# A change to a kernel

A Trainium2 kernel in raw Bass. Each change is traced through the code before it is run; then its result is given, and at the end why.

## The inputs

From the reference program:

~~~python
D_MODEL = 1024
BATCH = 1
SEQ = 256
DEPTH = 2
N_HEADS = 8
HEAD_DIM = D_MODEL // N_HEADS
ROT_DIM = HEAD_DIM // 4
ROPE_THETA = 500000.0
D_FF = ((8 * D_MODEL // 3 + 255) // 256) * 256
MOBA_BLOCK = 256
MOBA_TOPK = 3
MOBA_Q_CHUNK = 64
SB_Q_BLOCK = 128
N_A_LAYERS = DEPTH // 2
N_B_LAYERS = DEPTH - N_A_LAYERS
DEEPNORM_ALPHA = (2.0 * DEPTH) ** 0.25
DEEPNORM_BETA = (8.0 * DEPTH) ** -0.25
LN_EPS = 1e-5
N_SUB = 3
NEG_INF = -1e30
kernel_name = 'yoco_moba_stickbreak_macaron_deepnorm_adaln'
_drawn_inputs = setup_inputs
def setup_inputs(seed: int = 0) -> dict:
    key = jax.random.key(seed)
    ks = jax.random.split(key, 14)
    d, f = D_MODEL, D_FF
    nrm = jax.random.normal
    return {
        'x': nrm(ks[0], (BATCH, SEQ, d), jnp.float32),
        'c': nrm(ks[1], (BATCH, d), jnp.float32),
        'w_ada': nrm(ks[2], (DEPTH, d, 3 * N_SUB * d), jnp.float32) * (0.1 * d ** -0.5),
        'b_ada': nrm(ks[3], (DEPTH, 3 * N_SUB * d), jnp.float32) * 0.01,
        'ln_g': 1.0 + 0.02 * nrm(ks[4], (DEPTH, N_SUB, d), jnp.float32),
        'ln_b': 0.02 * nrm(ks[5], (DEPTH, N_SUB, d), jnp.float32),
        'w_ffn_in': nrm(ks[6], (DEPTH, 2, d, 2 * f), jnp.float32) * d ** -0.5,
        'w_ffn_out': nrm(ks[7], (DEPTH, 2, f, d), jnp.float32) * (f ** -0.5 * DEEPNORM_BETA),
        'w_qkv_a': nrm(ks[8], (N_A_LAYERS, d, 3 * d), jnp.float32) * d ** -0.5,
        'w_q_b': nrm(ks[9], (N_B_LAYERS, d, d), jnp.float32) * d ** -0.5,
        'w_kv_ada': nrm(ks[10], (d, 2 * d), jnp.float32) * (0.1 * d ** -0.5),
        'b_kv_ada': nrm(ks[11], (2 * d,), jnp.float32) * 0.01,
        'w_kv_b': nrm(ks[12], (d, 2 * d), jnp.float32) * d ** -0.5,
        'w_o': nrm(ks[13], (DEPTH, d, d), jnp.float32) * (d ** -0.5 * DEEPNORM_BETA),
    }
def setup_inputs(seed=0):
    import zlib
    import numpy as np
    out = dict(_drawn_inputs(seed))
    spreads = {}
    factors = {'b_ada': 8.0, 'b_kv_ada': 8.0}
    for name, (base, spread) in spreads.items():
        noise = np.random.default_rng([zlib.crc32(name.encode()), seed]).standard_normal(out[name].shape)
        drawn = base * np.exp(spread * noise) if base else spread * noise
        out[name] = __import__('jax').numpy.asarray(drawn.astype(out[name].dtype))
    for name, factor in factors.items():
        out[name] = (out[name] * factor).astype(out[name].dtype)
    return out
~~~

## The kernel

This version passes the check below. Parts that the changes do not touch are left out, as marked.

~~~python
from contextlib import ExitStack
import numpy as np
import concourse.bass as bass
from concourse import mybir
F32 = mybir.dt.float32
F32R = mybir.dt.float32r
BF16 = mybir.dt.bfloat16
ACT = mybir.ActivationFunctionType
ALU = mybir.AluOpType
AX = mybir.AxisListType
P = 128
D = 1024
SEQ = 256
KT = D // P
TT = SEQ // P
HEADS = 8
DH = D // HEADS
ROT = DH // 4
DFF = 2816
STEPS = DFF // 256
LOOPS = (STEPS - 3) // 2
DEPTH = 2
ALPHA = (2.0 * DEPTH) ** 0.25
EPS = 1e-5
SCALE = DH ** -0.5
CH = 2048
RAW = 6
STAGED = 8
SPL = 3
MODS = 9
FFN_CHUNKS = 3 * STEPS
N_FFN = [0] * 4
N_FFN[0] = 0
N_QKV = N_FFN[0] + FFN_CHUNKS
N_WO = [N_QKV + 12, 0]
N_FFN[1] = N_WO[0] + 4
N_KV = N_FFN[1] + FFN_CHUNKS
N_FFN[2] = N_KV + 8
N_Q = N_FFN[2] + FFN_CHUNKS
N_WO[1] = N_Q + 4
N_FFN[3] = N_WO[1] + 4
N_ALL = N_FFN[3] + FFN_CHUNKS
KV = 2
ORDER = [(0, 0), (0, 1), (0, 3), (0, 4), (0, 6), (0, 7), (0, 2), (0, 5),
         (KV, 0), (KV, 1), (1, 0), (1, 1), (0, 8),
         (1, 3), (1, 4), (1, 6), (1, 7), (1, 2), (1, 5), (1, 8)]
UNITS = len(ORDER)
BIAS_AT = [{0: 0, KV: MODS, 1: MODS + 2}[layer] + j for layer, j in ORDER]
def unit(layer, j):
    return ORDER.index((layer, j))
H_OF = [(unit(0, 0), unit(0, 1), None),
        (unit(0, 3), unit(0, 4), 0),
        (unit(0, 6), unit(0, 7), 1),
        (unit(KV, 0), unit(KV, 1), 2),
        (unit(1, 0), unit(1, 1), None),
        (unit(1, 3), unit(1, 4), 3),
        (unit(1, 6), unit(1, 7), 4)]
GATE_OF = [unit(0, 2), unit(0, 5), unit(0, 8), unit(1, 2), unit(1, 5), unit(1, 8)]
def kept(u):
    return sum(v not in GATE_OF for v in range(u + 1))
FIRST_UNIT = [unit(0, 3), unit(KV, 0), unit(1, 3), None]
START_PRODUCTS = (24, 24)
WAIT_PRODUCTS = (13, 6)
GATE_W = [0.5, 1.0, 0.5, 0.5, 1.0, 0.5]
C_ID, C_TRI, C_CAUSAL, C_STRICT, C_KEEP, C_COS, C_SIN, C_ROT = (
    0, 128, 256, 384, 512, 640, 896, 1152)
C_ALL = 1280
NORM_OF_FFN = [0, 2, 3, 5]
LAST_CHUNK = [N_FFN[0] + FFN_CHUNKS - 1, N_WO[0] + 3, N_FFN[1] + FFN_CHUNKS - 1,
              N_FFN[2] + FFN_CHUNKS - 1, N_WO[1] + 3, N_FFN[3] + FFN_CHUNKS - 1]
H_OF_FFN = [0, 2, 4, 6]
def build(nc, x, c, w_ada, b_ada, ln_g, ln_b, w_ffn_in, w_ffn_out, w_qkv_a, w_q_b,
          w_kv_ada, b_kv_ada, w_kv_b, w_o, consts, out):
    ctx = ExitStack()
    with ctx:
        def sb(name, shape, dt=F32):
            return ctx.enter_context(nc.sbuf_tensor(name, shape, dt))
        def sem(name):
            return ctx.enter_context(nc.semaphore(name))
        raw = sb("raw", [P, RAW, CH])
        w_hi = sb("w_hi", [P, SPL, CH], F32R)
        w_lo = sb("w_lo", [P, SPL, CH], F32R)
        ada = sb("ada", [P, 2, 2, 1024])
        acc = sb("acc", [P, 1024])
        bias0 = sb("bias0", [P, 1024])
        x_sb = sb("x_sb", [P, TT, D])
        hT_hi = sb("hT_hi", [P, KT, SEQ], F32R)
# ... lines 88 to 97 left out
        v_sb = sb("v_sb", [P, TT, D])
        cst = sb("cst", [P, C_ALL])
        modT = sb("modT", [P, UNITS, KT])
        coef = sb("coef", [P, len(H_OF), 2, KT])
        rowsT = sb("rowsT", [P, 256])
# ... lines 103 to 118 left out
        acc0 = tmp[:, 512:1536]
        ident = cst[:, C_ID:C_ID + P]
        tri = cst[:, C_TRI:C_TRI + P]
        causal = cst[:, C_CAUSAL:C_CAUSAL + P]
        strict = cst[:, C_STRICT:C_STRICT + P]
        keep = cst[:, C_KEEP:C_KEEP + P]
        ident_b, causal_b, strict_b = (masks[:, i, :] for i in range(3))
        cos_t = cst[0:ROT, C_COS:C_COS + SEQ]
        sin_t = cst[0:ROT, C_SIN:C_SIN + SEQ]
        rot_m = cst[0:ROT, C_ROT:C_ROT + P]
        silu_t = tmp[:, 0:512].rearrange("p (j t) -> p j t", j=2)
        a_full = tmp[:, 512:1024].rearrange("p (j t) -> p j t", j=2)
# ... lines 131 to 136 left out
        psum = ctx.enter_context(nc.psum_tensor("psum", [P, 8, 512], F32))
# ... lines 138 to 143 left out
        start_bank = [y[2:4], y[0:2]]
        raw_in = [sem(f"raw_in{i}") for i in range(RAW)]
        w_hi_ready = sem("w_hi_ready")
        w_lo_ready = sem("w_lo_ready")
        w_used = sem("w_used")
        ada_in = [sem(f"ada_in{i}") for i in range(2)]
        staged_in = [sem(f"staged_in{i}") for i in range(3)]
        bias_in = sem("bias_in")
        acc_steps = sem("acc_steps")
        unit_out = sem("unit_out")
        mod_ready = sem("mod_ready")
        second_half_kept = sem("second_half_kept")
        masks_ready = sem("masks_ready")
        cst_in = sem("cst_in")
        x_in = sem("x_in")
        c_in = sem("c_in")
        rows_in = sem("rows_in")
        set_up = sem("set_up")
        cond_ready = sem("cond_ready")
        rows_turned = sem("rows_turned")
# ... lines 164 to 181 left out
        sd_ready = sem("sd_ready")
        xn_ready = sem("xn_ready")
        centre_done = sem("centre_done")
        x_scaled_done = sem("x_scaled_done")
        x_ready = sem("x_ready")
        out_done = sem("out_done")
        proj_kept = sem("proj_kept")
        rot_ready = sem("rot_ready")
        rope_done = sem("rope_done")
        score_ready = sem("score_ready")
        nmax_ready = sem("nmax_ready")
        exp_done = sem("exp_done")
        prob_ready = sem("prob_ready")
        probT_ready = sem("probT_ready")
        probT_kept = sem("probT_kept")
        pv_ready = sem("pv_ready")
        yT_hi_ready = sem("yT_hi_ready")
        yT_lo_ready = sem("yT_lo_ready")
        z_ready = sem("z_ready")
        abs_done = sem("abs_done")
        expn_done = sem("expn_done")
        ln1p_done = sem("ln1p_done")
        keepsum_ready = sem("keepsum_ready")
        stick_ready = sem("stick_ready")
        weight_ready = sem("weight_ready")
        def bank_of(i):
            return start_bank if i == 0 else tr_bank
        block = ctx.enter_context(nc.Block())
        def rows_by_tile(w):
            return w.rearrange("(k p) n -> p k n", p=P)
        def ada_view(w):
            return w.rearrange("(p k) n -> p k n", k=8)
        def columns_chunk(w, start):
            return [rows_by_tile(w)[:, half * 4:half * 4 + 4, bass.ds(start, 256)] for half in range(2)]
        def inner_chunk(w, start):
            return [rows_by_tile(w)[:, :, bass.ds(start + half * DFF, P)] for half in range(2)]
        def rows_chunk(w, start):
            return [rows_by_tile(w[bass.ds(start + half * P, P), :]) for half in range(2)]
        def staged(m):
            if m < RAW:
                return raw[:, m, :].rearrange("p (k n) -> p k n", k=2), raw_in[m]
            return ada[:, m % 2, :, :], staged_in[m % 2]
        PROJ = ([(N_QKV + i, w_qkv_a[0], 256 * i) for i in range(12)],
                [(N_KV + i, w_kv_b, 256 * i) for i in range(8)],
                [(N_Q + i, w_q_b[0], 256 * i) for i in range(4)])
        @block.sync
        def _(sp):
            def load(n, halves, at=None):
                if at is not None or n >= RAW:
                    sp.wait_ge(w_lo_ready, n - RAW + 1 if at is None else at + (n - RAW + 1))
                else:
                    sp.wait_ge(acc_steps, 2 * n + 2)
                for half, src in enumerate(halves):
                    dst = raw[:, n % RAW, half * (CH // 2):(half + 1) * (CH // 2)]
                    sp.dma_start(dst.rearrange("p (k n) -> p k n", n=src.shape[2]), src).then_inc(raw_in[n % RAW], 16)
            def load_step(w_in, w_out, n, s, b=None):
                at, c = (None, 0) if b is None else (6 * b, 512 * b)
                load(n + 3 * s - 1, inner_chunk(w_in, c + 256 * s), at)
                load(n + 3 * s, inner_chunk(w_in, c + (256 * s + P)), at)
                load(n + 3 * s + 1, rows_chunk(w_out, c + 256 * (s - 1)), at)
            def load_ffn(f):
                w_in, w_out, n = w_ffn_in[f // 2, f % 2], w_ffn_out[f // 2, f % 2], N_FFN[f]
                load(n, inner_chunk(w_in, 0))
                load(n + 1, inner_chunk(w_in, P))
                peeled = 2 if f == 0 else 0
                for s in range(1, 1 + peeled):
                    load_step(w_in, w_out, n, s)
                if f == 0:
                    sp.dma_start(cst[:, P:], consts[:, P:]).then_inc(cst_in, 16)
                with sp.Fori(0, (STEPS - 1 - peeled) // 2) as b:
                    for s in (1 + peeled, 2 + peeled):
                        load_step(w_in, w_out, n, s, b)
                load(n + FFN_CHUNKS - 1, rows_chunk(w_out, DFF - 256))
            def load_wo(layer):
                for j in range(4):
                    load(N_WO[layer] + j, rows_chunk(w_o[layer], 256 * j))
            sp.dma_start(cond[:, :], c.rearrange("a (p k) -> p (a k)", k=8)).then_inc(c_in, 16)
            for m in range(STAGED):
                dst, landed = staged(m)
                src = ada_view(w_ada[0])[:, 2 * (m % 4):2 * (m % 4) + 2, D * (m // 4):D * (m // 4 + 1)]
                if m < STAGED - 1:
                    sp.dma_start(dst, src).then_inc(landed, 16)
                else:
                    sp.dma_start(dst[:, 0, :], src[:, 0, :]).then_inc(landed, 16)
                    sp.dma_start(dst[:, 1, :], src[:, 1, :]).then_inc(staged_in[2], 16)
                if m == 3:
                    sp.dma_start(cst[:, 0:P], consts[:, 0:P]).then_inc(cst_in, 16)
            for t in range(TT):
                sp.dma_start(x_sb[:, t, :], x[0, t * P:(t + 1) * P, :]).then_inc(x_in, 16)
            load_ffn(0)
            for n, w, at in PROJ[0]:
                load(n, columns_chunk(w, at))
            load_wo(0)
            load_ffn(1)
            for n, w, at in PROJ[1]:
                load(n, columns_chunk(w, at))
            load_ffn(2)
            for n, w, at in PROJ[2]:
                load(n, columns_chunk(w, at))
            load_wo(1)
            load_ffn(3)
            for t in range(TT):
                for half in range(2):
                    sp.wait_ge(x_ready, 2 * 5 + 2 * t + half + 1)
                    cols = slice(half * (D // 2), (half + 1) * (D // 2))
                    sp.dma_start(out[0, t * P:(t + 1) * P, cols], x_sb[:, t, cols]).then_inc(out_done, 16)
            sp.wait_ge(out_done, 64)
        @block.gpsimd
        def _(pool):
            def load_unit(u):
                layer, j = ORDER[u]
                w, b = (w_kv_ada, b_kv_ada) if layer == KV else (w_ada[layer], b_ada[layer])
                if u in GATE_OF:
                    g = GATE_OF.index(u)
                    if g:
                        pool.wait_ge(acc_steps, 8 * GATE_OF[g - 1] + 1)
                    else:
                        pool.wait_ge(set_up, 1)
                    pool.dma_start(bias0[0:1, :], b[j * D:(j + 1) * D].rearrange("(a n) -> a n", a=1))\
                        .then_inc(bias_in, 16)
                for q in range(4):
                    pool.wait_ge(acc_steps, 8 * u + 2 * q - 2)
                    pool.dma_start(ada[:, q % 2, :, :],
                                   ada_view(w)[:, 2 * q:2 * q + 2, j * D:(j + 1) * D])\
                        .then_inc(ada_in[q % 2], 16)
            for u in range(STAGED // 4, UNITS):
                load_unit(u)
        @block.scalar
        def _(act):
            def split_hi(n, at=0, turn=0):
                act.wait_ge(raw_in[n % RAW], 32 * (n // RAW + 1) + 16 + 32 * turn)
                if n >= SPL:
                    act.wait_ge(w_used, n + at - SPL + 1)
                nc.scalar.activation(w_hi[:, n % SPL, :], raw[:, n % RAW, :], ACT.Copy).then_inc(w_hi_ready, 1)
            def silu(f, n, s, t, at=0):
                act.wait_ge(w_used, (n + 3 * s - 1 if s else n) + t + 1 + at)
                nc.scalar.activation(silu_t[:, t, :], gu[t][:, 0:SEQ], ACT.Silu).then_inc(silu_ready, 1)
            def inner_hi(f, s, t, turn=0):
                act.wait_ge(a_ready, 2 * STEPS * f + 2 * s + t + 1 + 4 * turn)
                nc.scalar.activation(a_hi[:, s % 2, t, :], a_full[:, t, :], ACT.Copy).then_inc(a_hi_ready, 1)
            def ffn_step(f, n, s, at=0, turn=0):
                for t in range(2):
                    silu(f, n, s, t, at)
                    split_hi(n + 3 * s + 2 + t, at, turn)
                    inner_hi(f, s, t, turn)
                split_hi(n + 3 * s + 4, at, turn)
            def ffn(f):
                first_unit = FIRST_UNIT[f]
                n = N_FFN[f]
                ffn_step(f, n, 0)
                with act.Fori(0, LOOPS) as b:
                    for s in (1, 2):
                        ffn_step(f, n, s, at=6 * b, turn=b)
                    if first_unit is not None:
                        keep_unit(b + first_unit)
                load_ln_rows(NORM_OF_FFN[f])
                ffn_step(f, n, STEPS - 2)
                s = STEPS - 1
                silu(f, n, s, 0)
                split_hi(n + 3 * s + 2)
                inner_hi(f, s, 0)
                silu(f, n, s, 1)
                if f < 3:
                    split_hi(n + 3 * s + 3)
                inner_hi(f, s, 1)
                nc.scalar.preload_act_table(ACT.Sqrt)
                keep_gate(NORM_OF_FFN[f])
            def keep_unit(u, tiles=KT):
                act.wait_ge(unit_out, u + 1)
                for k in range(tiles):
                    src = misc[k // 4][:, (k % 4) * P:(k % 4 + 1) * P]
                    last = nc.scalar.activation(src, src, ACT.Copy,
                                                accum_out=modT[:, bass.ds(u, 1), k:k + 1].rearrange("p a k -> p (a k)"))
                last.then_inc(mod_ready, 1)
            def load_ln_rows(i):
                if i:
                    act.wait_ge(x_ready, 2 * i)
                act.dma_start(g_row[:, :], ln_g[i // 3, i % 3, :].partition_broadcast(P)).then_inc(ln_row_in, 16)
                act.dma_start(b_row[:, :], ln_b[i // 3, i % 3, :].partition_broadcast(P)).then_inc(ln_row_in, 16)
            def keep_gate(i):
                act.wait_ge(unit_out, GATE_OF[i] + 1)
                nc.scalar.activation(gate[:, :], misc2, ACT.Copy, scale=-GATE_W[i], bias=GATE_W[i])\
                  .then_inc(gate_ready, 1)
            def h_modulate(i, t, hi_too=False):
                act.wait_ge(turned, 4 * i + 2 * t + 1)
                act.wait_ge(coef_ready, i + 1)
                for k in range(KT // 2):
                    last = nc.scalar.activation(h_fulls[t][:, k, :], bank_of(i)[t][0][:, k * P:(k + 1) * P], ACT.Identity,
                                                scale=coef[:, i, 0, k:k + 1], bias=coef[:, i, 1, k:k + 1])
                    if t == 1 and k % 2 == 1:
                        last.then_inc(h_act, 1)
                        if hi_too:
# ... lines 374 to 379 left out
            def h_hi(i, t):
                if t == 1:
                    for pair in range(4):
                        h_hi_pair(i, pair)
                    return
                act.wait_ge(h_act, 3 * i + 1)
                nc.scalar.activation(hT_hi[:, 0:4, 0:P], h_fulls[0][:, 0:4, :], ACT.Copy).then_inc(h_hi_ready, 1)
                act.wait_ge(h_dve, 3 * i + 1)
                nc.scalar.activation(hT_hi[:, 4:8, 0:P], h_fulls[0][:, 4:8, :], ACT.Copy).then_inc(h_hi_ready, 1)
            def h_hi_pair(i, pair):
                act.wait_ge(h_act if pair < 2 else h_dve, 3 * i + 2 + pair % 2)
                k = 2 * pair
                nc.scalar.activation(hT_hi[:, k:k + 2, P:SEQ], h_fulls[1][:, k:k + 2, :], ACT.Copy)\
                  .then_inc(h_hi_ready, 1)
            def deviation(i, t):
                act.wait_ge(mean_ready, 2 * i + t + 1)
                nc.scalar.activation(y_tok[t], z[:, t, :], ACT.Square, bias=nmean[:, t:t + 1],
                                     accum_out=sq[:, t:t + 1]).then_inc(sq_ready, 1)
                act.wait_ge(sq_ready, 2 * i + t + 1)
                nc.scalar.activation(sd[:, t:t + 1], sq[:, t:t + 1], ACT.Sqrt, scale=1.0 / D, bias=eps_t[:, 0:1])\
                  .then_inc(sd_ready, 1)
            def norm(i, h, last_chunk):
                deviation(i, 0)
                h_modulate(h, 0)
                deviation(i, 1)
                h_hi(h, 0)
                h_modulate(h, 1, hi_too=True)
                split_hi(last_chunk + 2)
            def keep_yT(layer, h):
                act.wait_ge(pv_ready, HEADS * layer + h + 1)
                nc.scalar.activation(hT_hi[:, h, :], gu[h % 2][:, 0:SEQ], ACT.Copy).then_inc(yT_hi_ready, 1)
            nc.scalar.preload_act_table(ACT.Silu)
            for r, w in enumerate((ln_g, ln_b)):
                act.dma_start(tmp[0:48, r * P:(r + 1) * P], w.rearrange("l s (k p) -> (l s k) p", p=P))\
                   .then_inc(rows_in, 16)
            for block_, row, b, first, rows in ((0, 0, b_ada[0], 0, 72), (0, 72, b_kv_ada, 0, 8),
                                                (1, 0, b_kv_ada, 8, 8), (1, 8, b_ada[1], 0, 72)):
                act.dma_start(tmp[row:row + rows, (2 + block_) * P:(3 + block_) * P],
                              b.rearrange("(k p) -> k p", p=P)[first:first + rows, :]).then_inc(rows_in, 16)
# ... lines 419 to 430 left out
            norm(0, 1, LAST_CHUNK[0])
            n = N_QKV
            for i in range(8):
                split_hi(n + i + 2)
# ... lines 435 to 442 left out
            def keep_v(i):
                act.wait_ge(w_used, n + 8 + i + 1)
                nc.scalar.activation(v_sb[:, :, 256 * i:256 * i + 256],
                                     gu[i % 2].rearrange("p (t n) -> p t n", t=2), ACT.Copy).then_inc(proj_kept, 1)
            def soft_exp(h):
                act.wait_ge(nmax_ready, h + 1)
                if h >= 2:
                    act.wait_ge(probT_ready, h - 1)
                nc.scalar.activation(prob[:, h % 2, 0:P], y[h % 2][:, 0:P], ACT.Exp, scale=SCALE,
                                     bias=nmx[:, h, 0:1], accum_out=rs[:, h, 0:1])
                nc.scalar.activation(prob[:, h % 2, P:384], y[h % 2][:, P:384], ACT.Exp, scale=SCALE,
                                     bias=nmx[:, h, 1:2], accum_out=rs[:, h, 1:2]).then_inc(exp_done, 1)
            def keep_probT(h):
                act.wait_ge(probT_ready, h + 1)
                nc.scalar.activation(qT[:, h, :], y[2 + h % 2][:, 0:SEQ], ACT.Copy)
                nc.scalar.activation(kT[:, h, 0:P], y[2 + h % 2][:, SEQ:384], ACT.Copy).then_inc(probT_kept, 1)
# ... lines 459 to 467 left out
            keep_gate(1)
            split_hi(N_WO[0] + 2)
            keep_yT(0, 4)
            keep_yT(0, 5)
            split_hi(N_WO[0] + 3)
            keep_yT(0, 6)
            keep_yT(0, 7)
            split_hi(N_WO[0] + 4)
            nc.scalar.preload_act_table(ACT.Sqrt)
            norm(1, 2, LAST_CHUNK[1])
# ... lines 478 to 481 left out
            for i in range(8):
# ... lines 483 to 492 left out
                if i < 4:
                    nc.scalar.activation(kT[:, 2 * i:2 * i + 2, :], gu[i % 2].rearrange("p (h t) -> p h t", h=2),
                                         ACT.Copy).then_inc(proj_kept, 1)
                else:
                    nc.scalar.activation(v_sb[:, :, 256 * (i - 4):256 * (i - 4) + 256],
                                         gu[i % 2].rearrange("p (t n) -> p t n", t=2), ACT.Copy)\
# ... lines 499 to 502 left out
            nc.scalar.preload_act_table_set("natural_log_exp_and_others")
            n = N_Q
            def stick_logs(h):
                act.wait_ge(z_ready, h + 1)
                if h >= 4:
                    act.wait_ge(pv_ready, HEADS + h - 3)
                nc.scalar.activation(stick[:, h % 4, :], y[h % 4][:, 0:384], ACT.Abs).then_inc(abs_done, 1)
                act.wait_ge(abs_done, h + 1)
                nc.scalar.activation(stick[:, h % 4, :], stick[:, h % 4, :], ACT.Exp, scale=-1.0).then_inc(expn_done, 1)
                act.wait_ge(expn_done, h + 1)
                nc.scalar.activation(stick[:, h % 4, :], stick[:, h % 4, :], ACT.Ln, bias=1.0).then_inc(ln1p_done, 1)
            def stick_weights(h):
                act.wait_ge(stick_ready, h + 1)
                nc.scalar.activation(stick[:, h % 4, :], y[h % 4][:, 0:384], ACT.Exp).then_inc(weight_ready, 1)
# ... lines 517 to 528 left out
            for h in range(2, HEADS + 3):
# ... lines 530 to 535 left out
                if h == HEADS:
                    split_hi(N_WO[1] + 1)
                if h == HEADS + 2:
                    split_hi(N_WO[1] + 2)
# ... lines 540 to 549 left out
        def _(dve):
            steps = [0]
            def own(instruction):
                steps[0] += 1
                instruction.then_inc(dve_step, 1)
                dve.wait_ge(dve_step, steps[0])
            def split_lo(n, at=0):
                dve.wait_ge(w_hi_ready, n + at + 1)
                nc.vector.tensor_tensor(w_lo[:, n % SPL, :], raw[:, n % RAW, :], w_hi[:, n % SPL, :].bitcast(F32),
                                        ALU.subtract).then_inc(w_lo_ready, 1)
            def accumulate(u, q, gate_i=None):
                sums = acc[:, :]
                if isinstance(u, int) and u < STAGED // 4:
# ... lines 563 to 566 left out
                else:
                    src = ada[:, q % 2, :, :]
                    dve.wait_ge(ada_in[q % 2], 32 * u + (16 * (q // 2) + 16 - 8 * STAGED))
                    if q == 0:
                        dve.wait_ge(unit_out, u)
                for r in range(2):
# ... lines 573 to 575 left out
                    if q == 0 and r == 0:
                        if gate_i is None:
                            nc.vector.tensor_scalar(sums, src[:, r, :], factor, None, ALU.mult).then_inc(acc_steps, 1)
                            continue
                        dve.wait_ge(bias_in, 16 * gate_i + 16)
                        base = bias0[:, :]
                    else:
                        dve.wait_ge(acc_steps, 8 * u + 2 * q + r)
                        base = sums
                    nc.vector.scalar_tensor_tensor(out=sums, in0=src[:, r, :], scalar=factor, in1=base,
                                                   op0=ALU.mult, op1=ALU.add).then_inc(acc_steps, 1)
            def coefficients(i):
                shift, scale, norm_i = H_OF[i]
# ... lines 589 to 603 left out
            def inner(f, s, t, turn=0):
                dve.wait_ge(silu_ready, 2 * STEPS * f + 2 * s + t + 1 + 4 * turn)
                nc.vector.tensor_tensor(a_full[:, t, :], gu[t][:, SEQ:2 * SEQ], silu_t[:, t, :], ALU.mult)\
                  .then_inc(a_ready, 1)
            def inner_lo(f, s, t, turn=0):
                dve.wait_ge(a_hi_ready, 2 * STEPS * f + 2 * s + t + 1 + 4 * turn)
                nc.vector.tensor_tensor(a_lo[:, s % 2, t, :], a_full[:, t, :], a_hi[:, s % 2, t, :].bitcast(F32),
                                        ALU.subtract).then_inc(a_lo_ready, 1)
            def ffn_step(f, n, s, at=0, turn=0, u=None, parts=((), (), ()), gate_i=None):
                for t in range(2):
                    inner(f, s, t, turn)
                    for q in parts[t]:
                        accumulate(u, q, gate_i)
                    split_lo(n + 3 * s + 2 + t, at)
                    inner_lo(f, s, t, turn)
                for q in parts[2]:
                    accumulate(u, q, gate_i)
                split_lo(n + 3 * s + 4, at)
# ... lines 622 to 659 left out
            def h_lo_half(i, half):
                dve.wait_ge(h_hi_ready, 6 * i + half + 1)
                nc.vector.tensor_tensor(hT_lo[:, 4 * half:4 * half + 4, 0:P],
                                        h_fulls[0][:, 4 * half:4 * half + 4, :],
                                        hT_hi[:, 4 * half:4 * half + 4, 0:P].bitcast(F32),
                                        ALU.subtract).then_inc(h_lo_ready, 1)
            def h_lo_pair(i, pair):
                dve.wait_ge(h_hi_ready, 6 * i + 2 + pair + 1)
                k = 2 * pair
                nc.vector.tensor_tensor(hT_lo[:, k:k + 2, P:SEQ], h_fulls[1][:, k:k + 2, :],
                                        hT_hi[:, k:k + 2, P:SEQ].bitcast(F32), ALU.subtract).then_inc(h_lo_ready, 1)
            def residual(t, c0, width, part):
                cols = slice(c0, c0 + width)
                own(nc.vector.tensor_tensor(z[:, t, cols], y_tok[t][:, cols], gate[:, cols], ALU.mult))
                own(nc.vector.scalar_tensor_tensor(out=z[:, t, cols], in0=x_sb[:, t, cols], scalar=ALPHA,
                                                   in1=z[:, t, cols], op0=ALU.mult, op1=ALU.add,
                                                   accum_out=total[:, part:part + 1]))
            def residual_first(i):
                dve.wait_ge(gate_ready, i + 1)
                dve.wait_ge(y_ready, 2 * i + 1)
                residual(0, 0, D, 0)
                nc.vector.tensor_scalar(nmean[:, 0:1], total[:, 0:1], -1.0 / D, None, ALU.mult).then_inc(mean_ready, 1)
                dve.wait_ge(y_ready, 2 * i + 2)
                residual(1, 0, D // 2, 1)
            def residual_second(i):
                dve.wait_ge(w_used, LAST_CHUNK[i] + 1)
                residual(1, D // 2, D // 2, 2)
                nc.vector.tensor_scalar(nmean[:, 1:2], total[:, 1:2], total[:, 2:3], -1.0 / D, ALU.add, ALU.mult)\
                  .then_inc(mean_ready, 1)
            def normalise(i, t):
                dve.wait_ge(sd_ready, 2 * i + t + 1)
                own(nc.vector.reciprocal(rstd[:, t:t + 1], sd[:, t:t + 1]))
                for half in range(2):
                    part = z[:, t, half * (D // 2):(half + 1) * (D // 2)]
                    nc.vector.tensor_scalar(part, part, nmean[:, t:t + 1], rstd[:, t:t + 1],
                                            ALU.add, ALU.mult).then_inc(xn_ready, 1)
            def x_scaled(i, t):
                dve.wait_ge(ln_row_in, 32 * (i + 1))
                dve.wait_ge(xn_ready, 4 * i + 2 * t + 2)
                nc.vector.tensor_tensor(x_sb[:, t, :], z[:, t, :], g_row[:, :], ALU.mult).then_inc(x_scaled_done, 1)
            def x_shifted(i, t):
                dve.wait_ge(x_scaled_done, 2 * i + t + 1)
                nc.vector.tensor_tensor(x_sb[:, t, :], x_sb[:, t, :], b_row[:, :], ALU.add).then_inc(x_ready, 1)
# ... lines 703 to 715 left out
            def last_norm(i):
                def centred(t):
                    nc.vector.scalar_tensor_tensor(out=x_sb[:, t, :], in0=z[:, t, :], scalar=nmean[:, t:t + 1],
                                                   in1=g_row[:, :], op0=ALU.add, op1=ALU.mult).then_inc(centre_done, 1)
                def scaled(t):
                    dve.wait_ge(sd_ready, 2 * i + t + 1)
                    own(nc.vector.reciprocal(rstd[:, t:t + 1], sd[:, t:t + 1]))
                    dve.wait_ge(centre_done, t + 1)
                    for half in range(2):
                        cols = slice(half * (D // 2), (half + 1) * (D // 2))
                        nc.vector.scalar_tensor_tensor(out=x_sb[:, t, cols], in0=x_sb[:, t, cols],
                                                       scalar=rstd[:, t:t + 1], in1=b_row[:, cols],
                                                       op0=ALU.mult, op1=ALU.add).then_inc(x_ready, 1)
# ... lines 729 to 736 left out
                scaled(1)
            def keep_yT(layer, h):
                dve.wait_ge(yT_hi_ready, HEADS * layer + h + 1)
                nc.vector.tensor_tensor(hT_lo[:, h, :], gu[h % 2][:, 0:SEQ], hT_hi[:, h, :].bitcast(F32),
                                        ALU.subtract).then_inc(yT_lo_ready, 1)
            def keep_second_half(u):
                dve.wait_ge(unit_out, u + 1)
                nc.vector.reduce_sum(modT[:, u, KT // 2:KT], misc[1].rearrange("p (k n) -> p k n", n=P), AX.X)\
                  .then_inc(second_half_kept, 1)
            nc.vector.memset(eps_t[:, :], EPS)
            nc.vector.memset(neg_ones[:, :], -1.0)
            nc.vector.memset(zeros[:, :], 0.0)
            nc.vector.memset(bias0[:, :], 0.0).then_inc(set_up, 1)
            dve.wait_ge(cond_ready, 1)
            for u in range(2):
# ... lines 752 to 771 left out
            def rope(i):
                side = (qT, kT)[i // 4][0:ROT, 2 * (i % 4):2 * (i % 4) + 2, :]
                two = [ROT, 2, SEQ]
                dve.wait_ge(rot_ready, i + 1)
                if i:
                    dve.wait_ge(rope_done, i)
                own(nc.vector.tensor_tensor(rope_t.rearrange("p (h t) -> p h t", h=2),
                                            misc[i % 2][0:ROT, :].rearrange("p (h t) -> p h t", h=2),
                                            sin_t.unsqueeze(1).to_broadcast(two), ALU.mult))
                own(nc.vector.tensor_tensor(side, side, cos_t.unsqueeze(1).to_broadcast(two), ALU.mult))
                nc.vector.tensor_tensor(side, side, rope_t.rearrange("p (h t) -> p h t", h=2), ALU.add)\
                  .then_inc(rope_done, 1)
            for i in range(8):
# ... lines 785 to 787 left out
                if i == 0:
                    dve.wait_ge(cst_in, 32)
                    for m, mask in enumerate((ident, causal, strict)):
                        last = nc.vector.tensor_copy(masks[:, m, :], mask)
# ... lines 792 to 794 left out
            def soft_max(h):
                dve.wait_ge(score_ready, h + 1)
                nc.vector.reduce_max(mx[:, h, 0:1], y[h % 2][:, 0:P], AX.X)
                own(nc.vector.reduce_max(mx[:, h, 1:2], y[h % 2][:, P:384], AX.X))
                nc.vector.tensor_scalar(nmx[:, h, :], mx[:, h, :], -SCALE, None, ALU.mult).then_inc(nmax_ready, 1)
            def soft_scale(h):
                dve.wait_ge(exp_done, h + 1)
                own(nc.vector.reciprocal(rinv[:, h, :], rs[:, h, :]))
                nc.vector.tensor_scalar(prob[:, h % 2, 0:P], prob[:, h % 2, 0:P], rinv[:, h, 0:1], None, ALU.mult)
                nc.vector.tensor_scalar(prob[:, h % 2, P:384], prob[:, h % 2, P:384], rinv[:, h, 1:2], None,
                                        ALU.mult).then_inc(prob_ready, 1)
# ... lines 806 to 844 left out
            def stick_sums(h):
                dve.wait_ge(ln1p_done, h + 1)
                if h >= 2:
                    dve.wait_ge(stick_ready, h - 1)
                own(nc.vector.scalar_tensor_tensor(out=sp_t[:, h % 2, :], in0=y[h % 4][:, 0:384], scalar=0.0,
                                                   in1=stick[:, h % 4, :], op0=ALU.max, op1=ALU.add))
                nc.vector.tensor_tensor(sp_t[:, h % 2, 0:P], sp_t[:, h % 2, 0:P], keep, ALU.mult)
                nc.vector.tensor_tensor(sp_t[:, h % 2, SEQ:384], sp_t[:, h % 2, SEQ:384], keep, ALU.mult)\
                  .then_inc(keepsum_ready, 1)
# ... lines 854 to 872 left out
        def _(pe):
            def three(dst, stat, mov, start, stop):
                (s_hi, s_lo), (m_hi, m_lo) = stat, mov
                nc.tensor.matmul(dst, s_hi, m_hi, start=start, stop=False)
                nc.tensor.matmul(dst, s_hi, m_lo, start=False, stop=False)
                return nc.tensor.matmul(dst, s_lo, m_hi, start=False, stop=stop)
            def w_cols(n, k, j, inner):
                at, width = (j * 1024 + k * P if inner else k * 256 + j * P), P
                return w_hi[:, n % SPL, at:at + width], w_lo[:, n % SPL, at:at + width]
            def w_wide(n, k):
                at = k * 256
                return w_hi[:, n % SPL, at:at + 256], w_lo[:, n % SPL, at:at + 256]
            def w_rows(n, j, half):
                at = j * 1024 + half * 512
                return w_hi[:, n % SPL, at:at + 512], w_lo[:, n % SPL, at:at + 512]
            def h_all(k):
                return hT_hi[:, k, :], hT_lo[:, k, :]
            def h_tok(k, t):
                return hT_hi[:, k, t * P:(t + 1) * P], hT_lo[:, k, t * P:(t + 1) * P]
            def turn_tile(src, t, ready=None, banks=tr_bank):
                for k in range(KT):
                    if ready and k % 4 == 0:
                        pe.wait_ge(ready[0], ready[1] + k // 4)
                    last = nc.tensor.transpose(banks[t][k // 4][:, (k % 4) * P:(k % 4 + 1) * P],
                                               src[:, t, k * P:(k + 1) * P], ident)
                    if k % 4 == 3:
                        last.then_inc(turned, 1)
            def turn_unit(u, sums=acc):
                pe.wait_ge(acc_steps, 8 * u + 8)
                for k in range(KT):
                    last = nc.tensor.transpose(misc[k // 4][:, (k % 4) * P:(k % 4 + 1) * P],
                                               sums[:, k * P:(k + 1) * P], ident)
                last.then_inc(unit_out, 1)
            def spread_gate(i):
                pe.wait_ge(acc_steps, 8 * GATE_OF[i] + 8)
                for half in range(2):
                    last = nc.tensor.matmul(misc[half], neg_ones[:, :], acc[:, half * 512:(half + 1) * 512],
                                            start=True, stop=True)
                last.then_inc(unit_out, 1)
            def columns_out(n, dst, inner=False, at=0, h=None):
                pe.wait_ge(w_lo_ready, n + at + 1)
                for j in range(2):
                    for k in range(KT):
                        if h is not None and j == 0 and k % 2 == 0:
                            pe.wait_ge(h_lo_ready, 6 * h + (2, 3, 5, 6)[k // 2])
                        last = three(dst[:, j * SEQ:(j + 1) * SEQ], w_cols(n, k, j, inner), h_all(k),
                                     k == 0, k == KT - 1)
                last.then_inc(w_used, 1)
            def tokens_out(n, dst, signal_first=False):
                pe.wait_ge(w_lo_ready, n + 1)
                for t in range(TT):
                    for k in range(KT):
                        last = three(dst[:, t * 256:(t + 1) * 256], h_tok(k, t), w_wide(n, k),
                                     k == 0, k == KT - 1)
                    if t == 0 and signal_first:
                        last.then_inc(kv_tile_done, 1)
                last.then_inc(w_used, 1)
            def clear(bank):
                nc.tensor.matmul(bank, zeros[:, 0:P], zeros[:, :], start=True, stop=False)
            def stay_busy(times):
                for _ in range(times):
                    nc.tensor.matmul(gu[0], zeros[:, 0:P], zeros[:, :], start=True, stop=True)
            def first_pair(n, h, src, ready, inner=False):
                if src is not None:
                    for t in range(TT):
                        turn_tile(src, t, ready(t))
                        if inner and t == 1:
                            clear(y[2])
                            clear(y[3])
                        stay_busy(WAIT_PRODUCTS[t] - (2 if inner and t == 1 else 0))
                for c in range(2):
                    if c == 1 and n == N_FFN[2]:
                        pe.wait_ge(proj_kept, 20)
                    columns_out(n + c, gu[c], inner, h=None if c else h)
            def add_rows(n, operand, t, first=False, last=False, halves=(0, 1)):
                for j in range(2):
                    hi, lo = operand(j, t)
                    for half in halves:
                        m = w_rows(n, j, half)
                        dst = y[2 * t + half]
                        nc.tensor.matmul(dst, hi, m[0], start=first and j == 0, stop=False)
                        nc.tensor.matmul(dst, hi, m[1], start=False, stop=False)
                        end = nc.tensor.matmul(dst, lo, m[0], start=False, stop=last and j == 1)
                return end
            def last_pair(n, operands, waits):
                for c in range(2):
                    pe.wait_ge(w_lo_ready, n + c + 1)
                    pe.wait_ge(*waits[c])
                    end = add_rows(n + c, operands[c], 0, last=c == 1)
# ... lines 962 to 969 left out
            def in_tile(f, n, s, t, at=0, turn=0):
                pe.wait_ge(a_ready, 2 * STEPS * f + 2 * s + t - 1 + 4 * turn)
                columns_out(n + 3 * s - 1 + t, gu[t], inner=True, at=at)
            def inner(s):
                return lambda j, t: (a_hi[:, s % 2, j, t * P:(t + 1) * P], a_lo[:, s % 2, j, t * P:(t + 1) * P])
            def inner_done(f, s, turn=0):
                return a_lo_ready, 2 * STEPS * f + 2 * s + 2 + 4 * turn
            def ffn_out(f, n, s, at=0, turn=0):
                pe.wait_ge(*inner_done(f, s, turn))
                pe.wait_ge(w_lo_ready, n + 3 * s + 4 + at + 1)
                add_rows(n + 3 * s + 4, inner(s), 0)
                add_rows(n + 3 * s + 4, inner(s), 1).then_inc(w_used, 1)
            def ffn(f, src, ready):
# ... lines 983 to 996 left out
                for t in range(2):
                    in_tile(f, n, STEPS - 1, t)
                pe.wait_ge(mod_ready, kept(GATE_OF[NORM_OF_FFN[f]]))
                spread_gate(NORM_OF_FFN[f])
                last_pair(n + FFN_CHUNKS - 2, (inner(STEPS - 2), inner(STEPS - 1)),
                          (inner_done(f, STEPS - 2), inner_done(f, STEPS - 1)))
            def normed(i):
                return lambda t: (xn_ready, 4 * i + 2 * t + 1)
            def weigh_values(layer, h, first, second):
                if layer == 0:
                    pe.wait_ge(probT_kept, h + 1)
                if h >= 2:
                    pe.wait_ge(yT_lo_ready, HEADS * layer + h - 1)
                nc.tensor.matmul(gu[h % 2][:, 0:SEQ], v_sb[:, 0, h * DH:(h + 1) * DH], first, start=True, stop=False)
                nc.tensor.matmul(gu[h % 2][:, P:SEQ], v_sb[:, 1, h * DH:(h + 1) * DH], second, start=False, stop=True)\
                  .then_inc(pv_ready, 1)
            def heads_pair(j):
                return lambda jj, t: h_tok(2 * j + jj, t)
            def output_rows(layer, j):
                pe.wait_ge(yT_lo_ready, HEADS * layer + 2 * j + 2)
                pe.wait_ge(w_lo_ready, N_WO[layer] + j + 1)
                add_rows(N_WO[layer] + j, heads_pair(j), 0, first=j == 0)
                add_rows(N_WO[layer] + j, heads_pair(j), 1, first=j == 0).then_inc(w_used, 1)
            def output_end(layer):
                last_pair(N_WO[layer] + 2, (heads_pair(2), heads_pair(3)),
                          ((yT_lo_ready, HEADS * layer + 6), (yT_lo_ready, HEADS * layer + 8)))
            pe.wait_ge(set_up, 1)
            pe.wait_ge(cst_in, 16)
            pe.wait_ge(rows_in, 96)
            for r in range(2):
# ... lines 1027 to 1043 left out
            def rotate(i):
                pe.wait_ge(proj_kept, i + 1)
                if i >= 2:
                    pe.wait_ge(rope_done, i - 1)
                nc.tensor.matmul(misc[i % 2], rot_m,
                                 (qT, kT)[i // 4][0:ROT, 2 * (i % 4):2 * (i % 4) + 2, :].rearrange("p h t -> p (h t)"),
                                 start=True, stop=True).then_inc(rot_ready, 1)
            first_pair(N_QKV, 1, z, normed(0))
            pe.wait_ge(cst_in, 32)
            rotate(0)
            for i in range(2, 8):
# ... lines 1055 to 1057 left out
            def scores(h):
                pe.wait_ge(rope_done, 4 + h // 2 + 1)
                if h >= 2:
                    pe.wait_ge(exp_done, h - 1)
                s = y[h % 2]
                nc.tensor.matmul(s[:, 0:P], qT[:, h, 0:P], kT[:, h, 0:P], start=True, stop=False)
                nc.tensor.matmul(s[:, 0:P], ident_b, causal_b, start=False, stop=True)
                nc.tensor.matmul(s[:, P:384], qT[:, h, P:SEQ], kT[:, h, :], start=True, stop=False)
                nc.tensor.matmul(s[:, SEQ:384], ident_b, causal_b, start=False, stop=True).then_inc(score_ready, 1)
            def turn_probs(h):
                pe.wait_ge(prob_ready, h + 1)
                if h >= 2:
                    pe.wait_ge(probT_kept, h - 1)
                for b in range(3):
                    last = nc.tensor.transpose(y[2 + h % 2][:, b * P:(b + 1) * P], prob[:, h % 2, b * P:(b + 1) * P],
                                               ident)
                last.then_inc(probT_ready, 1)
            def values_out(i):
                pe.wait_ge(proj_kept, 8 + i - 1)
                tokens_out(N_QKV + 8 + i, gu[i % 2])
# ... lines 1078 to 1110 left out
            def stick_scores(h):
                s = y[h % 4]
                nc.tensor.matmul(s[:, 0:SEQ], kT[:, h, 0:P], qT[:, h, :], start=True, stop=True)
                nc.tensor.matmul(s[:, SEQ:384], kT[:, h, P:SEQ], qT[:, h, P:SEQ], start=False, stop=True,
                                 skip_group_check=True).then_inc(z_ready, 1)
            def stick_log_weights(h):
                pe.wait_ge(keepsum_ready, h + 1)
                s, first, second = y[h % 4], sp_t[:, h % 2, 0:SEQ], sp_t[:, h % 2, SEQ:384]
                for dst, stat, mov in ((s[:, 0:SEQ], tri, first), (s[:, P:SEQ], neg_ones[:, :], second),
                                       (s[:, SEQ:384], tri, second), (s[:, 0:P], ident_b, strict_b),
                                       (s[:, SEQ:384], ident_b, strict_b)):
                    last = nc.tensor.matmul(dst, stat, mov, start=False, stop=True, skip_group_check=True)
                last.then_inc(stick_ready, 1)
# ... lines 1124 to 1144 left out
_INS = ["x", "c", "w_ada", "b_ada", "ln_g", "ln_b", "w_ffn_in", "w_ffn_out", "w_qkv_a", "w_q_b",
# ... lines 1146 to 1164 left out
def kernel(**inputs):
# ... lines 1166 to 1169 left out
    for name in _INS:
        a = np.ascontiguousarray(inputs[name])
        arrays["in_" + name] = a
        args.append(nc.dram_tensor("in_" + name, a.shape, mybir.dt.from_np(a.dtype), kind="ExternalInput").ap())
    arrays["in_consts"] = shape_constants()
    args.append(nc.dram_tensor("in_consts", (P, C_ALL), F32, kind="ExternalInput").ap())
    args.append(nc.dram_tensor("out", (1, SEQ, D), F32, kind="ExternalOutput").ap())
# ... lines 1177 to 1180 left out
~~~

## The check

Each version is built for the chip and then run in the instruction-level simulator with its race detector on. The run must end, and the outputs must be finite and agree with the reference within bounds. A version can fail by a data race, a semaphore race, a deadlock, NaN or inf, wrong values, a read of memory that it has not written, or a refusal by the build. The simulator fills memory that was never written with NaN and refuses most reads of bytes that still belong to an earlier tile.

## Change 1, to the kernel above

~~~diff
--- before.py
+++ after.py
@@ -224,33 +224,60 @@
         PROJ = ([(N_QKV + i, w_qkv_a[0], 256 * i) for i in range(12)],
                 [(N_KV + i, w_kv_b, 256 * i) for i in range(8)],
                 [(N_Q + i, w_q_b[0], 256 * i) for i in range(4)])
+        taken = {}
+        for f in range(4):
+            steps = [(1 + 2 * b + i, ((1, 1, 0))) for b in range(LOOPS) for i in range(2)] if FIRST_UNIT[f] is not None else []
+            for s, counts in steps + [(STEPS - 2, (2, 1, 1))]:
+                for i in range(3):
+                    taken[N_FFN[f] + 3 * s + 2 + i] = counts[i]
+        for i in range(2, 6):
+            taken[N_QKV + i + 3] = 1
+        taken[N_Q + 4] = 2
+        taken[N_WO[1] + 1] = 2
         @block.sync
         def _(sp):
-            def load(n, halves, at=None):
-                if at is not None or n >= RAW:
-                    sp.wait_ge(w_lo_ready, n - RAW + 1 if at is None else at + (n - RAW + 1))
+            filled = [4 * (STAGED // 4)]
+            def load_quarter(u, q):
+                layer, j = ORDER[u]
+                w, b = (w_kv_ada, b_kv_ada) if layer == KV else (w_ada[layer], b_ada[layer])
+                if u in GATE_OF and q == 0:
+                    g = GATE_OF.index(u)
+                    if g:
+                        sp.wait_ge(acc_steps, 8 * GATE_OF[g - 1] + 1)
+                    else:
+                        sp.wait_ge(set_up, 1)
+                    sp.dma_start(bias0[0:1, :], b[j * D:(j + 1) * D].rearrange("(a n) -> a n", a=1))\
+                        .then_inc(bias_in, 16)
+                sp.wait_ge(acc_steps, 8 * u + 2 * q - 2)
+                sp.dma_start(ada[:, q % 2, :, :], ada_view(w)[:, 2 * q:2 * q + 2, j * D:(j + 1) * D])\
+                    .then_inc(ada_in[q % 2], 16)
+            def refill(n):
+                done = 4 * (STAGED // 4) + sum(c for m, c in taken.items() if m <= n - RAW)
+                while filled[0] < min(done + 2, 4 * UNITS):
+                    load_quarter(filled[0] // 4, filled[0] % 4)
+                    filled[0] += 1
+            def load(n, halves):
+                if n >= RAW:
+                    sp.wait_ge(w_lo_ready, n - RAW + 1)
                 else:
                     sp.wait_ge(acc_steps, 2 * n + 2)
                 for half, src in enumerate(halves):
                     dst = raw[:, n % RAW, half * (CH // 2):(half + 1) * (CH // 2)]
                     sp.dma_start(dst.rearrange("p (k n) -> p k n", n=src.shape[2]), src).then_inc(raw_in[n % RAW], 16)
-            def load_step(w_in, w_out, n, s, b=None):
-                at, c = (None, 0) if b is None else (6 * b, 512 * b)
-                load(n + 3 * s - 1, inner_chunk(w_in, c + 256 * s), at)
-                load(n + 3 * s, inner_chunk(w_in, c + (256 * s + P)), at)
-                load(n + 3 * s + 1, rows_chunk(w_out, c + 256 * (s - 1)), at)
+                if n >= RAW - 1:
+                    refill(n)
+            def load_step(w_in, w_out, n, s):
+                load(n + 3 * s - 1, inner_chunk(w_in, 256 * s))
+                load(n + 3 * s, inner_chunk(w_in, (256 * s + P)))
+                load(n + 3 * s + 1, rows_chunk(w_out, 256 * (s - 1)))
             def load_ffn(f):
                 w_in, w_out, n = w_ffn_in[f // 2, f % 2], w_ffn_out[f // 2, f % 2], N_FFN[f]
                 load(n, inner_chunk(w_in, 0))
                 load(n + 1, inner_chunk(w_in, P))
-                peeled = 2 if f == 0 else 0
-                for s in range(1, 1 + peeled):
+                for s in range(1, STEPS):
                     load_step(w_in, w_out, n, s)
-                if f == 0:
-                    sp.dma_start(cst[:, P:], consts[:, P:]).then_inc(cst_in, 16)
-                with sp.Fori(0, (STEPS - 1 - peeled) // 2) as b:
-                    for s in (1 + peeled, 2 + peeled):
-                        load_step(w_in, w_out, n, s, b)
+                    if f == 0 and s == 2:
+                        sp.dma_start(cst[:, P:], consts[:, P:]).then_inc(cst_in, 16)
                 load(n + FFN_CHUNKS - 1, rows_chunk(w_out, DFF - 256))
             def load_wo(layer):
                 for j in range(4):
@@ -286,26 +313,6 @@
                     cols = slice(half * (D // 2), (half + 1) * (D // 2))
                     sp.dma_start(out[0, t * P:(t + 1) * P, cols], x_sb[:, t, cols]).then_inc(out_done, 16)
             sp.wait_ge(out_done, 64)
-        @block.gpsimd
-        def _(pool):
-            def load_unit(u):
-                layer, j = ORDER[u]
-                w, b = (w_kv_ada, b_kv_ada) if layer == KV else (w_ada[layer], b_ada[layer])
-                if u in GATE_OF:
-                    g = GATE_OF.index(u)
-                    if g:
-                        pool.wait_ge(acc_steps, 8 * GATE_OF[g - 1] + 1)
-                    else:
-                        pool.wait_ge(set_up, 1)
-                    pool.dma_start(bias0[0:1, :], b[j * D:(j + 1) * D].rearrange("(a n) -> a n", a=1))\
-                        .then_inc(bias_in, 16)
-                for q in range(4):
-                    pool.wait_ge(acc_steps, 8 * u + 2 * q - 2)
-                    pool.dma_start(ada[:, q % 2, :, :],
-                                   ada_view(w)[:, 2 * q:2 * q + 2, j * D:(j + 1) * D])\
-                        .then_inc(ada_in[q % 2], 16)
-            for u in range(STAGED // 4, UNITS):
-                load_unit(u)
         @block.scalar
         def _(act):
             def split_hi(n, at=0, turn=0):
~~~

### Trace

1. The diff in order.
 - It adds `taken`, a Python dict from chunk number to a count of adaLN quarters.
 - It adds `load_quarter` on `sp`, which writes `bias0` and `ada[:, q % 2]` and increments `bias_in` and `ada_in`.
 - It adds `refill` with the build-time counter `filled`, starting at 8.
 - `load` loses `at` and ends with `refill(n)` for n >= 5.
 - `load_step` and `load_ffn` become static. The `cst[:, P:]` load moves inside the unrolled loop at s == 2.
 - The whole gpsimd block goes: 18 units of 4 quarters, the six bias loads, and their waits on `acc_steps` and `set_up`.

2. Unrolled weight loads. N_FFN = 0, 49, 90, 131; N_QKV = 33, N_WO = 45 and 127, N_KV = 82, N_Q = 123, N_ALL = 164. The old loop for f = 0 covered s = 3..10 with `at = 6*b`; for b = 3, s = 4 it gives chunk 12 - 1 + 18 = 29 and columns 1536 + 1024 = 2560. The static form at s = 10 gives 29 and 2560. The wait is 29 - 5 = 24 both ways. For f = 1..3, s = 1..10 are covered either way. The `cst` load still follows chunks 5, 6 and 7. This hunk preserves the chunk addresses and raw-slot waits.

3. Do the new DMAs suit the issuing engine? The quarter load is [128, 2, 1024] fp32 to fp32 with contiguous 4 KiB runs, the same form as the staged loads already on `sp`. The bias load is a [1, 1024] copy. Neither casts, accumulates or is indirect, and the Trainium skill's DMA page gives those to GpSimd. Descriptor counts are far under 65,535 per engine. Legal.

4. Can a quarter overwrite `ada` too early? Number quarters Q = 4u + q. The wait is `8 * u + 2 * q - 2` = 2Q - 2. Each quarter makes two `acc_steps`, so quarters through Q - 2 are finished, and Q - 2 was the previous user of slot Q % 2. For Q = 8 the wait is 14, so staged quarter 6 is read; for Q = 9 it is 16, so staged quarter 7 is read. For Q = 77 it is 152, which finishes quarter 75. The slot is safe for every issued load. One `ada_in` semaphore never has two quarters in flight, because the earlier one was consumed first. `bias0` keeps both former waits: `set_up` after the memset, then the earlier gate's first step.

5. Can the single `sp` queue block early? `refill(5)` has done = 8 and issues Q = 8 and 9, needing at most 16 steps, all from staged quarters issued before it. At a middle trip, n = 11 has n - RAW = 5. The keys for f = 0, s = 1 are 5, 6, 7 with counts 1, 1, 0, so done = 9 and Q = 10 is issued with wait 18. That is quarters 0 to 8, which the schedule puts before `split_lo(5)`, and `load(11)` has already waited for that split. The DVE calls that fix `parts` are partly left out, so agreement of the counts inside a step is not visible. The key layout does match `ffn_step`: parts 0, 1, 2 precede splits n+3s+2, +3, +4. With counts of at most 2, `done + 2` covers all quarters needed before a blocked split, provided another `refill` is reached.

6. Does `taken` total the right amount? For f = 0, 1, 2 there are 8 steps of 2, so 48. Four occurrences of STEPS - 2 = 9 give 16. The QKV keys 38..41 give 4. Keys 127 and 128 give 2 each. The sum is 72 = 18 units times 4. No keys overlap: f = 0 ends at 31 and f = 2 ends at 121. The total is right, but a total alone does not show that every load is issued.

7. Last trips. Are quarters 76..79, belonging to unit 19, all loaded? The f = 3 keys are 131 + 27 + 2 = 160, 161 and 162, with counts 2, 1, 1. The last chunk is `load(n + FFN_CHUNKS - 1, ...)` = load(163). Its refill sums only keys m <= 163 - 6 = 157. That excludes 160 to 162, so the sum is 72 - 4 = 68 and done = 8 + 68 = 76. The loop `while filled[0] < min(done + 2, 4 * UNITS)` stops at min(78, 80) = 78. Quarters 0 to 77 have been handled; 78 and 79 have not.

8. Does anything later issue them? After `load_ffn(3)` the `sp` body has only the output loop, waiting on `x_ready`, and `wait_ge(out_done, 64)`. `refill` is called only from `load`, and `load_quarter` only from `refill`. The removed block ran `for q in range(4)` for units 2 through 19 and has no replacement for these two loads. No path issues them.

9. Is the missing data waited for? `accumulate(19, 2)` waits `ada_in[0]` >= 32*19 + (16 + 16 - 64) = 576. Even quarters from 8 to 76 number 35, giving 560. For q = 3, `ada_in[1]` also needs 576; odd quarters 9 to 77 number 35, giving 560. These DMAs are the only increments of `ada_in` in the design: the staged ones use `raw_in` or `staged_in`. The printed PE line settles use of the unit: `spread_gate(5)` waits `acc_steps` >= 8*19 + 8 = 160. Consuming quarters through 77 yields 2*78 = 156.

10. Consequence chain. The DVE stops at the `ada_in[0]` wait in FFN 3. PE cannot pass `spread_gate(5)`, so `unit_out` never reaches 20. `keep_gate(5)` on ScalarE waits for `GATE_OF[5] + 1` = 20, so `gate_ready` never reaches 6 and the last residual cannot start. `x_ready` does not reach the first output threshold of 11, and `sp` waits there. A weight load cannot free it, since load 163 is already past or its own wait depends on the same stopped DVE.

11. Forecast: the tail omission occurs on every schedule and ends in a hang, ahead of any output comparison. The earlier slot reuse is closed by `acc_steps`. The unprinted placement of accumulations could at most add an earlier stall; it cannot supply quarters 78 and 79.

Verdict before the run: it deadlocks (chance of passing: 3 in 100).

### Result

The version deadlocked.

~~~text
DeadlockException: Deadlock detected!
simulate(): machine quiescent with 51 timeline(s) still parked — deadlock:
  core 0 I-1950: parked on SemWait { wait: SyncWait { sync_type: semaphore, id: 136, ant_name: Some("a_ready"), wait_mode: sem_ge_imm, wait_value: Some(87), wait_reg: None }, receive_overhead_ns: 8 }
  core 0 I-3344: parked on SemWait { wait: SyncWait { sync_type: semaphore, id: 109, ant_name: Some("ada_in0"), wait_mode: sem_ge_imm, wait_value: Some(576), wait_reg: None }, receive_overhead_ns: 11 }
  core 0 I-711: parked on SemWait { wait: SyncWait { sync_type: semaphore, id: 149, ant_name: Some("x_ready"), wait_mode: sem_ge_imm, wait_value: Some(11), wait_reg: None }, receive_overhead_ns: 0 }
[cut]
~~~

## Trying a fix

Steps 7 to 9 found it: `ada_in0` parked at 576 is `accumulate(19, 2)` waiting for quarter 78, and `x_ready` at 11 is `sp` in its output loop. A final `refill` after `load_ffn(3)` must issue quarters 78 and 79, with every weight load already queued.

~~~diff
--- before.py
+++ after.py
@@ -308,4 +308,5 @@
             load_wo(1)
             load_ffn(3)
+            refill(N_ALL + RAW)
             for t in range(TT):
                 for half in range(2):
~~~

The added `refill` counts keys up to 164, so `done` is 80 and quarters 78 and 79 go out behind `acc_steps` waits of 154 and 156. Those need only quarters 76 and 77, already issued. Both `ada_in` semaphores then reach 576. No weight load stands behind these waits. The hang was reached at quarter 78, so earlier refills kept up; a hidden race in the last steps is the remaining risk. Chance of passing: 94 in 100.

The patched version passed the check.

The run confirms that the build and simulator accept the patched version; it was not run on a chip. The patch cures the fault and keeps all of the change. The added waits hold back no weight load, because `load(163)` is already queued, and the output loop needs the last norm anyway. Lifting the bound in the last `refill` call inside `load` would be another place to mend.

## Why change 1 failed

The rule comes from the code: a wait needs increments that some instruction issues. Before the change, the gpsimd block ran `for q in range(4)` for every unit from 2 to 19, independent of the weight chunks, so no tail could be lost. A chip would hang too, since the two DMAs do not exist in the failing program (not run).

The trace in hindsight. The forecast was right, by the real cause. Steps 7 and 8 decided it, and step 9 gave the wait that the message shows. Step 10's PE and ScalarE waits are real and unreachable, though the message shows ScalarE parked earlier, in `inner_hi(3, 10, 0)`; that places the stop after `inner(3, 9, 1)`. Step 5 left the `parts` calls open because they are partly left out. The first run reached the tail of FFN 3 and the patched version ran to its end, so their placement causes no stall in the simulator.

To carry over. When loads from one queue are folded into another queue's loop with a lag (`n - RAW`), evaluate the issue count at the last call and compare it with the last consumer's wait; a correct total in the table does not show that the tail is issued.
